# A change to a kernel

A Trainium2 kernel in raw Bass. Each change is traced through the code before it is run; then its result is given, and at the end why.

## The inputs

From the reference program:

~~~python
D_MODEL = 1024
BATCH = 1
SEQ = 256
DEPTH = 2
GRID_W = 64
CTX_LEN = 256
D_FF = ((8 * D_MODEL // 3 + 255) // 256) * 256
HALF_STEP = 0.5
N_MOD = 9
RMS_EPS = 1e-6
NEG_INF = -1e30
CONV_CH = D_MODEL // 4
CONV_K = 3
POOL_CH = D_MODEL // 4
POOL_WINDOWS = (2, 4, 8, 16)
POOL_GROUP = POOL_CH // 4
NA_HEAD_DIM = 64
NA_CH = D_MODEL // 2
NA_HEADS = NA_CH // NA_HEAD_DIM
NA_KH_MAX = 8
NA_KW = 16
NA_QC = 16
NA_KB = NA_QC + NA_KW - 1
D_MIX = CONV_CH + POOL_CH + NA_CH
OFF_B = CONV_CH
OFF_C = 2 * CONV_CH
OFF_P = 3 * CONV_CH
OFF_Q = 3 * CONV_CH + POOL_CH
OFF_K = OFF_Q + NA_CH
OFF_V = OFF_K + NA_CH
D_IN = OFF_V + NA_CH
DEPTH_2 = 1
D_MIX_2 = D_MODEL
RET_HEADS = 4
RET_DK = 128
RET_DV = 128
RET_CHUNK = 128
NSA_HEADS = 8
NSA_KV_GROUPS = 2
NSA_HPG = NSA_HEADS // NSA_KV_GROUPS
NSA_DH = 64
CMP_LEN = 32
CMP_STRIDE = 16
CMP_HID = 256
SEL_BLOCK = 64
SEL_TOPN = 16
WINDOW = 512
Q_BLOCK = 128
FORCED_SCORE = 1e9
ROPE_THETA = 10000.0
PEER_HEADS = 8
PEER_NKEYS = 128
def setup_inputs(seed=0):
    out = dict(first_inputs(seed))
    for name, value in second_inputs(seed + 1).items():
        if name != "x":
            out[name + "_2"] = value
    return out
def setup_inputs(seed=0):
    import zlib
    import numpy as np
    out = dict(_drawn_inputs(seed))
    spreads = {}
    factors = {'b_mod': 3.187,
     'norm_g': 4.059,
     'rpb': 8.0,
     'b_ada_2': 3.094,
     'g_norm_mix_2': 7.786,
     'pe_cmp_k_2': 8.0,
     'pe_cmp_v_2': 7.004,
     'w_cmp_k1_2': 3.443,
     'b_cmp_k1_2': 8.0,
     'w_cmp_k2_2': 3.182,
     'b_cmp_v1_2': 41.377,
     'g_norm_ffn_2': 6.626,
     'g_norm_final_2': 7.736}
    for name, (base, spread) in spreads.items():
        noise = np.random.default_rng([zlib.crc32(name.encode()), seed]).standard_normal(out[name].shape)
        drawn = base * np.exp(spread * noise) if base else spread * noise
        out[name] = __import__('jax').numpy.asarray(drawn.astype(out[name].dtype))
    for name, factor in factors.items():
        out[name] = (out[name] * factor).astype(out[name].dtype)
    return out
~~~

## The kernel

This version passes the check below. Parts that the changes do not touch are left out, as marked.

~~~python
from contextlib import ExitStack
import numpy as np
import concourse.bass as bass
from concourse import mybir
F32 = mybir.dt.float32
F32R = mybir.dt.float32r
U32 = mybir.dt.uint32
ALU = mybir.AluOpType
ACT = mybir.ActivationFunctionType
AX = mybir.AxisListType.X
P = 128
D = 1024
KT = D // P
S = 256
# ... lines 15 to 31 left out
CH_B, CH_C, CH_POOL, CH_Q, CH_K = 2, 4, 6, 8, 12
NA_H, DH = 8, 64
GRID = 64
BIAS_ROWS = 6
R_Q, R_K, N_Q, N_KC, N_KS, N_KW, N_VC, R_G = 0, 4, 8, 12, 13, 14, 15, 16
# ... lines 37 to 39 left out
NSA_H, NSA_G = 8, 2
CMP_LEN, CMP_STRIDE = 32, 16
NCB = (S - CMP_LEN) // CMP_STRIDE + 1
PH, TOPK, NK = 8, 16, 128
# ... lines 44 to 46 left out
    at = 0
# ... lines 48 to 57 left out
    at = 0
# ... lines 59 to 66 left out
        self.sem, self.base = sem, base
    def at(self, n):
        return n + self.base
class Signal:
    def __init__(self, ctx, nc, name):
        self.sem = ctx.enter_context(nc.semaphore(name))
        self.base = 0
    def at(self, n):
        return n + self.base
    def passed(self, n):
        self.base += n
    def take(self, n):
        span = Span(self.sem, self.base)
        self.base += n
        return span
class Stream:
    def __init__(self, ctx, nc, segments):
        self.nc, self.segments = nc, segments
        self.ring = ctx.enter_context(nc.sbuf_tensor("weight_ring", [P, NS, UNIT], F32))
        self.hi = ctx.enter_context(nc.sbuf_tensor("weight_hi", [P, 2, UNIT], F32R))
        self.lo = ctx.enter_context(nc.sbuf_tensor("weight_lo", [P, 2, UNIT], F32R))
# ... lines 88 to 91 left out
        self.total = sum(n for _, n in segments)
        self.g0 = 0
    def take(self, n):
        view = Units(self, self.g0)
        self.g0 += n
        return view
# ... lines 98 to 121 left out
    def chunk(self, pe, c, j, out, x, n=KT, ready=None, before=0):
        for i in range(2):
            w_hi, w_lo = self.half(pe, c, j, i)
            for kt in range(KT // 2 * i, min(KT // 2 * (i + 1), n)):
# ... lines 126 to 128 left out
                last = product(self.nc, out, [((w_hi[:, b], w_lo[:, b]), x(kt))], start=(kt == 0), stop=(kt == n - 1))
            last.then_inc(self.used, 1)
    def load(self, eng, lo, hi):
        hi = min(hi, self.total)
# ... lines 133 to 150 left out
class Units(Stream):
    def __init__(self, stream, g0):
        self.nc, self.segments, self.total, self.g0 = stream.nc, stream.segments, stream.total, g0
        self.ring, self.hi, self.lo = stream.ring, stream.hi, stream.lo
        self.loaded, self.rounded, self.split, self.used = stream.loaded, stream.rounded, stream.split, stream.used
    def pair(self, pe, outs, x, ready):
        nc = self.nc
        for kt in range(KT):
# ... lines 159 to 163 left out
            for j in range(2):
                last = product(nc, outs[j], [((w[j][0][:, b], w[j][1][:, b]), x(kt))], start=(kt == 0), stop=(kt == KT - 1))
# ... lines 166 to 168 left out
def product(nc, out, pairs, start=True, stop=True):
# ... lines 170 to 182 left out
class Chip:
    def __init__(self, ctx, nc, dram):
        def sb(name, shape, dt=F32):
            return ctx.enter_context(nc.sbuf_tensor(name, shape, dt))
# ... lines 187 to 189 left out
        self.bank = [ctx.enter_context(nc.psum_tensor(f"bank{b}", [P, 512], F32)) for b in range(8)]
# ... lines 191 to 208 left out
        self.evicted, self.biased, self.x2_there = sig("evicted"), sig("biased"), sig("x2_there")
# ... lines 210 to 212 left out
        self.product, self.copied, self.added = sig("product"), sig("copied"), sig("added")
# ... lines 214 to 230 left out
        self.scored, self.scores_read, self.maxed = sig("scored"), sig("scores_read"), sig("maxed")
        self.exped, self.probs, self.turned = sig("exped"), sig("probs"), sig("turned")
        self.moved, self.mixed = sig("moved"), sig("mixed")
    def keep_warm(self, pe, bank, n):
        for _ in range(n):
            self.nc.tensor.matmul(self.bank[bank][:, 0:P], self.ones[:, :], self.ident[:, :], start=True, stop=True)
    def col(self, name, at=0, n=None):
        lo, size = COLS[name]
        return self.cols[:, lo + at:lo + (size if n is None else at + n)]
    def take(self, ctx, width, words):
        sb = lambda name, shape, dt: ctx.enter_context(self.nc.sbuf_tensor(f"{name}_{width}", shape, dt))
        self.hi, self.lo = sb("operand_hi", [P, KT, width], F32R), sb("operand_lo", [P, KT, width], F32R)
        self.arena, self.words = sb("arena", [P, words], F32), words
    def take_more(self, ctx, name, words=0, **more):
        sb = lambda n, shape, dt: ctx.enter_context(self.nc.sbuf_tensor(f"{n}_{name}", shape, dt))
# ... lines 246 to 249 left out
    def part(self, at, *shape):
        n = int(np.prod(shape))
        if at < self.words:
            assert at + n <= self.words
            flat = self.arena[:, at:at + n]
        else:
            flat = self.extension[:, at - self.words:at - self.words + n]
        if len(shape) == 1:
            return flat
        if len(shape) == 2:
            return flat.rearrange("p (a b) -> p a b", b=shape[1])
        return flat.rearrange("p (a b c) -> p a b c", b=shape[1], c=shape[2])
A_X, A_H, A_RSTD = 0, 4096, 8192
A_Y = A_H
A_WORDS = A_RSTD + 1024
A_U = A_WORDS
A_V = A_U + 8192
# ... lines 267 to 273 stand in the diff
A_GATE = A_ACC + 2 * 1024
A_FFN = A_GATE + 2 * T2 - A_WORDS
def in_order(eng, signal, instruction):
    signal.passed(1)
    instruction.then_inc(signal.sem, 1)
    eng.wait_ge(signal.sem, signal.base)
class OldNorm:
    def __init__(self, chip, x, h, root, rstd, gain, shift, groups, width, split=True):
        self.chip, self.x, self.h, self.root, self.rstd = chip, x, h, root, rstd
        self.gain, self.shift, self.groups, self.t = gain, shift, groups, width
        self.split = split
    def scalar(self, act):
# ... lines 286 to 289 left out
        for kt in range(KT):
# ... lines 291 to 296 left out
        for kt in range(KT):
# ... lines 298 to 305 left out
        for kt in range(KT):
# ... lines 307 to 314 left out
        for kt in range(KT):
# ... lines 316 to 325 left out
        for kt in range(KT):
# ... lines 327 to 329 left out
        for kt in range(KT):
# ... lines 331 to 346 left out
class Norm:
    def __init__(self, chip, x, h, gain, shift, groups, after=None, first=0, spare=3, adds=KT - 2):
        self.chip, self.x, self.h, self.gain, self.shift = chip, x, h, gain, shift
        self.groups, self.width, self.after, self.first, self.spare = groups, groups[-1][1], after, first, spare
        self.hi, self.lo = chip.hi, chip.lo
# ... lines 352 to 354 left out
        self.squared, self.summed = chip.squared.take(KT), chip.summed.take(1)
        self.gathered = chip.gathered.take(0 if self.by_sums else adds)
        self.rooted, self.inverted, self.rstd_there = chip.rooted.take(1), chip.inverted.take(1), chip.rstd_there.take(1)
        n = KT * len(groups)
        self.scaled, self.h_ready, self.split_in = chip.scaled.take(n), chip.h_ready.take(n), chip.split_in.take(KT)
        self.blocks = self.width // P
    def warm(self, act):
        at = self.warm_at
# ... lines 363 to 376 left out
        for kt in (range(KT) if self.by_sums else (0, KT - 1)):
# ... lines 378 to 411 left out
        lo, hi = self.groups[g]
# ... lines 413 to 418 left out
        for kt in range(KT):
# ... lines 420 to 425 left out
        lo, hi = self.groups[g]
# ... lines 427 to 433 left out
        for kt in range(KT):
# ... lines 435 to 439 left out
class DoubleNorm(Norm):
    def __init__(self, chip, x, h, after, first, final_gain):
# ... lines 442 to 444 left out
        self.ratio = chip.ratio.take(1)
        self.x2_there = chip.x2_there.take(KT)
# ... lines 447 to 489 left out
class Start:
    def __init__(self, chip, stream, norm):
        self.chip, self.norm = chip, norm
# ... lines 493 to 497 left out
        self.table, self.loaded_x, self.silued = chip.table.take(16), chip.loaded_x.take(16), chip.silued.take(1)
        self.first_summed, self.copied, self.turned = chip.first_summed.take(self.n), chip.copied.take(self.n), chip.turned.take(self.n)
    def sync(self, sp):
        chip, d = self.chip, self.chip.dram
# ... lines 502 to 506 left out
        chip, nc, d = self.chip, self.chip.nc, self.chip.dram
# ... lines 508 to 520 left out
    def tensor(self, pe):
        chip, nc = self.chip, self.chip.nc
        def turn(l):
            pe.wait_ge(self.copied.sem, self.copied.at(l + 1))
# ... lines 525 to 531 left out
        for l in range(self.n):
            pe.wait_ge(chip.mod_first[l % self.slots].sem, 16 * (l // self.slots + 1))
            if l >= 2:
                pe.wait_ge(self.copied.sem, self.copied.at(l - 1))
# ... lines 536 to 544 left out
    def scalar(self, act):
        chip, nc = self.chip, self.chip.nc
# ... lines 547 to 552 left out
        for kt in range(KT):
            self.norm.square(act, kt)
        self.norm.root(act)
        for l in range(self.n):
# ... lines 557 to 559 left out
            nc.scalar.activation(self.sums[0:2, l % 2, :], chip.bank[l % 2][0:2, 0:256], ACT.Copy)\
                .then_inc(self.copied.sem, 1)
# ... lines 562 to 564 left out
        chip, nc = self.chip, self.chip.nc
# ... lines 566 to 576 left out
class Modulation:
    def __init__(self, chip, first, n, groups, early=0):
        self.chip, self.first, self.n, self.groups, self.early = chip, first, n // 2, groups, early
# ... lines 580 to 583 left out
        self.hi, self.lo = chip.extra["mod_hi"], chip.extra["mod_lo"]
        self.loaded = [s.take(32 * (self.n // 2)) for s in chip.mod_loaded]
        self.stepped = chip.mod_step.take(self.steps * self.n)
        self.rounded, self.halved, self.summed = (s.take(self.n) for s in (chip.mod_rounded, chip.mod_split, chip.mod_summed))
# ... lines 588 to 594 left out
    def gpsimd(self, pool):
        c, nc = self.chip, self.chip.nc
        def take(i, j):
            d = 2 * i + j
            pool.wait_ge(self.rounded.sem, self.rounded.at(d + 1))
            if d:
                pool.wait_ge(self.summed.sem, self.summed.at(d))
            n = 512 * self.groups
            nc.gpsimd.tensor_tensor(self.lo[:, 0:n], self.flat(j), self.hi[:, 0:n].bitcast(F32), ALU.subtract)\
                .then_inc(self.halved.sem, 1)
        for i in range(self.n // 2 - 1):
            for j in range(2):
                pool.wait_ge(self.stepped.sem, self.stepped.at(self.steps * (2 * i + j + 1)))
                self.load(pool, i + 1, j)
                take(i, j)
        for j in range(2):
            take(self.n // 2 - 1, j)
# ... lines 612 to 621 left out
        for kt in (2 * quarter, 2 * quarter + 1):
# ... lines 623 to 688 left out
def norm1(chip, layer, i, width, after=None, first=0, spare=3):
# ... lines 690 to 695 left out
    part = ([P, max(HIDDEN), T2], F32R)
    mod = ([P, 1024], F32R)
    chip.take_more(ctx, name, A_FFN, hidden_hi=part, hidden_lo=part, mod_hi=mod, mod_lo=mod)
class Ffn:
    def __init__(self, chip, stream, layer, which, norm, work=None, finish=None, gate_first=False, mixed_in=None):
        self.chip, self.layer, self.which, self.norm, self.t = chip, layer, which, norm, norm.width
        self.work, self.finish, self.gate_first, self.mixed_in = work, finish, gate_first, mixed_in
        self.x = chip.part(A_X, KT, T2)
        self.hi, self.lo = chip.hi, chip.lo
        self.hid_hi, self.hid_lo = chip.extra["hidden_hi"], chip.extra["hidden_lo"]
        self.gate_buf = chip.part(A_GATE, 2, T2)
        self.units = stream.take(FFN_UNITS)
        self.ffn_step, self.silu_done, self.gated = chip.ffn_step.take(2 * FT), chip.silu_done.take(FT), chip.gated.take(FT)
        self.added = chip.added.take(3 * KT)
# ... lines 710 to 724 left out
        chip, units, work, t = self.chip, self.units, self.work, self.t
# ... lines 726 to 757 left out
        chip, nc, units, work, t = self.chip, self.chip.nc, self.units, self.work, self.t
# ... lines 759 to 787 left out
        chip, nc, units, work, t = self.chip, self.chip.nc, self.units, self.work, self.t
# ... lines 789 to 830 left out
class MixIn:
    def __init__(self, chip, stream, layer, last, norm, ffn):
        self.chip, self.layer, self.last, self.norm, self.ffn = chip, layer, last, norm, ffn
        self.hi, self.lo = chip.hi, chip.lo
        self.u, self.v = chip.part(A_U, 16, T2), chip.part(A_V, 4, 512)
        self.bias = chip.part(A_BIAS, NA_H * BIAS_ROWS * GRID)
        self.width = [S if last and n < CH_K else T2 for n in range(16)]
        self.units = stream.take(20)
        self.table, self.evicted, self.biased = chip.table.take(48), chip.evicted.take(20), chip.biased.take(1)
    def sync(self, sp):
        chip, d = self.chip, self.chip.dram
# ... lines 842 to 848 left out
    def gpsimd(self, pool):
        chip, nc = self.chip, self.chip.nc
        pool.wait_ge(self.table.sem, self.table.at(48))
        pool.wait_ge(self.evicted.sem, self.evicted.at(4))
        for half in range(2):
            b = self.bias[half * GRID:(half + 1) * GRID, :].rearrange("p (r k) -> p r k", k=GRID)
            lo, hi = b[:, :, 0:GRID - 16], b[:, :, 16:GRID]
            in_order(pool, chip.pool_step, nc.gpsimd.affine_select(
                out=lo, in_=lo, compare_op=ALU.is_ge, fill=NEG, base=8,
                pattern=[[0, NA_H * BIAS_ROWS], [1, GRID - 16]], channel_multiplier=-1))
            last = nc.gpsimd.affine_select(
                out=hi, in_=hi, compare_op=ALU.is_ge, fill=NEG, base=7 - 16,
                pattern=[[0, NA_H * BIAS_ROWS], [-1, GRID - 16]], channel_multiplier=1)
# ... lines 862 to 865 left out
    def tensor(self, pe):
        chip, nc, units, hi, lo = self.chip, self.chip.nc, self.units, self.hi, self.lo
# ... lines 868 to 878 left out
        for n in range(4):
            for i in range(2):
                w = units.half(pe, 0, 16 + n, i)
                for tt in range(4):
                    q, kt = slice(tt * P, (tt + 1) * P), 2 * n + i
                    mm = product(nc, chip.bank[4 + tt][:, :], [((hi[:, kt, q], lo[:, kt, q]), w)],
                                 start=(kt == 0), stop=(kt == KT - 1))
                mm.then_inc(units.used, 1)
    def scalar(self, act):
        chip, nc, units = self.chip, self.chip.nc, self.units
# ... lines 889 to 896 left out
        for n in range(4):
            units.round(act, 0, 18 + n)
        act.wait_ge(units.used, units.used_at(19))
        for tt in range(4):
            nc.scalar.activation(self.v[:, tt, :], chip.bank[4 + tt][:, :], ACT.Copy).then_inc(self.evicted.sem, 1)
    def vector(self, dve):
        self.norm.invert(dve)
        self.norm.operands(dve)
        for n in range(20):
            self.units.subtract(dve, 0, n + 2)
class Mix:
    def __init__(self, chip, layer, last, mix_in):
# ... lines 909 to 929 stand in the diff
        chip, nc, layer, u, y, ng, t = self.chip, self.chip.nc, self.layer, self.u, self.y, self.ng, self.t
        eng = nc.gpsimd
        step = lambda ins: in_order(pool, chip.pool_step, ins)
        z, acc, tmp = self.z, self.acc, self.tmp
        evicted = self.mix_in.evicted
        step(eng.memset(z, 0.0))
        pool.wait_ge(evicted.sem, evicted.at(CH_POOL + 2))
        for b in range(2):
            uu = lambda n: u[:, n + b, 0:t].rearrange("p (g s) -> p g s", s=S)
            w = lambda k: chip.col("conv_w", (layer * 3 + k) * 2 + b, 1)
            step(eng.tensor_tensor(z[:, :, 1:S + 1], uu(CH_C), uu(0), ALU.mult))
            step(eng.tensor_scalar(acc, z[:, :, 0:S], w(0), None, ALU.mult))
# ... lines 942 to 946 left out
        for b in range(2):
# ... lines 948 to 952 left out
            for n in range(2 + 2 * b):
                gap, at = 1 << n, (2 << n) - 1
                step(eng.tensor_tensor(dst[:, :, at:wide], src[:, :, at:wide], src[:, :, at - gap:wide - gap], ALU.add))
                src, dst = dst, src
                if n >= 2 * b:
                    half, lo = n - 2 * b, 8 + gap - 1
                    q = slice(64 * half, 64 * half + 64)
                    inv = chip.extra["pool_inv"][q, b, :].unsqueeze(1).to_broadcast([64, ng, S])
                    step(eng.tensor_tensor(out[q, :, :], src[q, :, lo:lo + S], inv, ALU.mult))
            step(eng.tensor_tensor(out, out, vv, ALU.subtract))
        eng.sem_inc(self.mixed.sem, 1)
    def tensor(self, pe):
# ... lines 965 to 979 stand in the diff
            if w >= 2:
                pe.wait_ge(self.copied.sem, self.copied.at(w - 1))
            for kt in range((keys(g)[1] - keys(g)[0]) // P):
                mm = nc.tensor.transpose(chip.bank[2 + w % 2][:, kt * P:(kt + 1) * P],
# ... lines 984 to 1011 stand in the diff
                                  start=True, stop=True)
        mm.then_inc(self.product.sem, 1)
    def scalar(self, act):
        chip, nc, items, keys = self.chip, self.chip.nc, self.items, self.keys
        y, sc, pt, t = self.y, self.sc, self.pt, self.t
        def exps(w):
            g, h, qt = items[w]
            n = keys(g)[1] - keys(g)[0]
            act.wait_ge(self.maxed.sem, self.maxed.at(w + 1))
            nc.scalar.activation(sc[:, w % 4, 0:n], sc[:, w % 4, 0:n], ACT.Exp, bias=chip.nmax[:, w % 4:w % 4 + 1],
                                 accum_out=chip.rsum[:, w % 4:w % 4 + 1]).then_inc(self.exped.sem, 1)
# ... lines 1023 to 1040 stand in the diff
        for w in range(len(items)):
# ... lines 1042 to 1051 stand in the diff
    def vector(self, dve):
        chip, nc, items, keys = self.chip, self.chip.nc, self.items, self.keys
        sc, bias = self.sc, self.bias
# ... lines 1055 to 1061 stand in the diff
            if g == 0:
                r0 = (2 - 2 * qt) * GRID
                nc.vector.scalar_tensor_tensor(s[:, 0:S], bank[:, 0:S], 0.125, bias[:, h, r0:r0 + S], ALU.mult, ALU.add)
                nc.vector.tensor_scalar(s[:, S:T2], bank[:, S:T2], 0.125, None, ALU.mult)\
                    .then_inc(self.scores_read.sem, 1)
            else:
                nc.vector.tensor_scalar(s[:, 0:n], bank[:, 0:n], 0.125, None, ALU.mult)\
                    .then_inc(self.scores_read.sem, 1)
            dve.wait_ge(self.scores_read.sem, self.scores_read.at(w + 1))
            nc.vector.tensor_reduce(chip.nmax[:, w % 4:w % 4 + 1], s[:, 0:n], AX.X, ALU.max, negate=True)\
                .then_inc(self.maxed.sem, 1)
        def normalise(w):
            g, h, qt = items[w]
            n = keys(g)[1] - keys(g)[0]
# ... lines 1076 to 1078 left out
            nc.vector.tensor_scalar(sc[:, w % 4, 0:n], sc[:, w % 4, 0:n], r, None, ALU.mult).then_inc(self.probs.sem, 1)
# ... lines 1080 to 1086 left out
class AddProduct:
    def __init__(self, chip, stream, x, y, gate, groups, mix=None):
        self.chip, self.x, self.y, self.gate, self.groups, self.mix = chip, x, y, gate, groups, mix
        self.hi, self.lo, self.t = chip.hi, chip.lo, groups[-1][1]
        self.units = stream.take(KT)
        self.copied, self.split_in, self.added = chip.copied.take(KT), chip.split_in.take(KT), chip.added.take(KT)
# ... lines 1093 to 1098 left out
        chip, units, t = self.chip, self.units, self.t
# ... lines 1100 to 1105 left out
    def scalar(self, act):
# ... lines 1107 to 1109 left out
        for kt in range(KT):
            nc.scalar.activation(self.hi[:, kt, 0:t], self.y[:, kt, 0:t], ACT.Copy).then_inc(self.copied.sem, 1)
# ... lines 1112 to 1117 left out
    def vector(self, dve):
        chip, nc, units, t = self.chip, self.chip.nc, self.units, self.t
        for kt in range(KT):
            dve.wait_ge(self.copied.sem, self.copied.at(kt + 1))
# ... lines 1122 to 1144 left out
B_SC, B_PTS, B_PTC = B_HID + 128, B_HID + 128 + 2048, B_HID + 128 + 2048 + 1536
# ... lines 1146 to 1155 left out
class Proj:
    def __init__(self, chip, stream, norm):
        self.chip, self.norm = chip, norm
        norm.hi, norm.lo = self.hi, self.lo = chip.hi, chip.lo
# ... lines 1160 to 1164 left out
        self.units = stream.take(28)
        self.table, self.evicted = chip.table.take(80), chip.evicted.take(N_PROJ // 2)
# ... lines 1167 to 1177 left out
    def tensor(self, pe):
        chip, nc, units, hi, lo = self.chip, self.chip.nc, self.units, self.hi, self.lo
# ... lines 1180 to 1188 left out
        for i, width in enumerate((512, 2 * P + 24)):
            for n in range(4):
                for m in range(2):
                    w_hi, w_lo = units.half(pe, 0, N_PROJ + 4 * i + n, m)
                    for tt in range(2):
                        q, kt = slice(tt * P, (tt + 1) * P), 2 * n + m
                        mm = product(nc, chip.bank[2 + 2 * i + tt][:, 0:width],
                                     [((hi[:, kt, q], lo[:, kt, q]), (w_hi[:, 0:width], w_lo[:, 0:width]))],
                                     start=(kt == 0), stop=(kt == KT - 1))
                    mm.then_inc(units.used, 1)
    def scalar(self, act):
        chip, nc, units, u = self.chip, self.chip.nc, self.units, self.u
# ... lines 1201 to 1229 left out
    at, n = TAB[name]
    return chip.part(B_TAB + at, *(shape or (n,)))
def stage_rope(chip):
    nc, u = chip.nc, chip.part(B_U, N_PROJ, S)
    pairs = [(n, min(n + 2, ROPE_ALL)) for n in range(0, ROPE_ALL, 2)]
    with nc.Block() as block:
        @block.tensor
        def _(pe):
            for k, (lo, hi) in enumerate(pairs):
                perm = table(chip, "perm128" if lo < ROPE_WIDE else "perm64")
                mm = nc.tensor.matmul(chip.bank[k][:, 0:(hi - lo) * S], perm,
                                      u[:, lo:hi, :].rearrange("p a b -> p (a b)"), start=True, stop=True)
                mm.then_inc(chip.turned.sem, 1)
        @block.vector
        def _(dve):
# ... lines 1245 to 1255 left out
def stage_retention(chip):
# ... lines 1257 to 1262 left out
    with nc.Block() as block:
        @block.tensor
        def _(pe):
            def scores(h):
                if h >= 2:
                    pe.wait_ge(chip.probs.sem, chip.probs.at(h - 1))
                q, k, b = u[:, R_Q + h, :], u[:, R_K + h, :], chip.bank[h % 2]
                nc.tensor.matmul(b[:, 0:S], k[:, 0:P], q, start=True, stop=True)
                nc.tensor.matmul(b[:, S:384], k[:, P:S], q[:, P:S], start=True, stop=True).then_inc(chip.scored.sem, 1)
            scores(0)
            for h in range(RET_H):
                if h + 1 < RET_H:
                    scores(h + 1)
# ... lines 1276 to 1278 left out
                nc.tensor.matmul(o[:, P:S], rv[:, 1, h * P:(h + 1) * P], sr[:, h % 2, S:384], start=False, stop=True)\
                    .then_inc(chip.product.sem, 1)
            pe.wait_ge(chip.copied.sem, chip.copied.at(2))
# ... lines 1282 to 1289 left out
        def _(act):
            nc.scalar.activation(u[:, R_G:R_G + RET_H, :], u[:, R_G:R_G + RET_H, :], ACT.Silu).then_inc(chip.silu_done.sem, 1)
            for n, part in enumerate(halves):
                act.wait_ge(chip.product.sem, chip.product.at(2 * n + 2))
                nc.scalar.activation(ry[:, part], chip.bank[2 + n][:, :], ACT.Copy).then_inc(chip.copied.sem, 1)
# ... lines 1295 to 1301 left out
        def _(dve):
            for h in range(RET_H):
                dve.wait_ge(chip.scored.sem, chip.scored.at(h + 1))
                if h >= 2:
                    dve.wait_ge(chip.product.sem, chip.product.at(h - 1))
# ... lines 1307 to 1309 left out
            dve.wait_ge(chip.copied.sem, chip.copied.at(2))
# ... lines 1311 to 1320 left out
    for sig, n in ((chip.scored, 4), (chip.probs, 4), (chip.product, 4), (chip.copied, 2), (chip.summed, 4),
                   (chip.squared, 1), (chip.rooted, 1), (chip.scaled, 1), (chip.silu_done, 1)):
        sig.passed(n)
def stage_compress(chip):
# ... lines 1325 to 1335 left out
    sc = s_c[:, :, 0:NCB]
    with nc.Block() as block:
        @block.vector
        def _(dve):
# ... lines 1340 to 1355 left out
            dve.wait_ge(chip.scored.sem, chip.scored.at(1))
            for qt in range(2):
                for g in range(2):
                    last = nc.vector.scalar_tensor_tensor(
                        s_c[:, 8 * qt + g:8 * qt + 8:2, 0:NCB],
                        chip.bank[6 + g][:, 64 * qt:64 * qt + 64].rearrange("p (h n) -> p h n", n=16)[:, :, 0:NCB], 0.125,
                        add[:, qt, 0:NCB].unsqueeze(1).to_broadcast([P, 4, NCB]), ALU.mult, ALU.add)
            in_order(dve, chip.dve_step, last)
            in_order(dve, chip.dve_step, nc.vector.tensor_reduce(top, sc, AX.X, ALU.max))
            nc.vector.tensor_tensor(sc, sc, top.unsqueeze(2).to_broadcast([P, 16, NCB]), ALU.subtract).then_inc(chip.maxed.sem, 1)
            dve.wait_ge(chip.exped.sem, chip.exped.at(1))
            for qt in range(2):
                last = nc.vector.tensor_tensor(s_c[:, 8 * qt:8 * qt + 8, 0:NCB], s_c[:, 8 * qt:8 * qt + 8, 0:NCB],
                                               mask01[:, qt, 0:NCB].unsqueeze(1).to_broadcast([P, 8, NCB]), ALU.mult)
            in_order(dve, chip.dve_step, last)
            in_order(dve, chip.dve_step, nc.vector.tensor_reduce(tot, sc, AX.X, ALU.add))
# ... lines 1372 to 1375 left out
            nc.vector.tensor_tensor(sc, sc, tot.unsqueeze(2).to_broadcast([P, 16, NCB]), ALU.mult).then_inc(chip.probs.sem, 1)
        @block.tensor
        def _(pe):
            pe.wait_ge(chip.gated.sem, chip.gated.at(1))
            for n in range(2):
                for m in range(2):
                    for j in range(16):
                        mm = nc.tensor.matmul(chip.bank[2 * n + m][:, 0:2 * NCB], w1[n][:, j, m * P:(m + 1) * P],
                                              blk[n][:, j, :], start=(j == 0), stop=(j == 15))
                    mm.then_inc(chip.product.sem, 1)
            pe.wait_ge(chip.silu_done.sem, chip.silu_done.at(4))
            for g in range(2):
# ... lines 1388 to 1390 left out
                for m in range(2):
                    mm = nc.tensor.matmul(chip.bank[5][0:NCB, 64 * g:64 * g + 64], hid[1][:, m, g * NCB:(g + 1) * NCB],
                                          w2[1][:, m, :], start=(m == 0), stop=(m == 1))
            mm.then_inc(chip.product.sem, 1)
            pe.wait_ge(chip.copied.sem, chip.copied.at(1))
            for qt in range(2):
                for hh in range(NSA_H):
                    po, n = 64 * (hh % 2), 4 * qt + hh // 2
                    mm = nc.tensor.matmul(chip.bank[6 + hh % 2][:, n * 16:n * 16 + NCB], u[po:po + 64, N_Q + hh // 2, qt * P:(qt + 1) * P],
                                          kc[po:po + 64, 0:NCB], start=True, stop=True)
            mm.then_inc(chip.scored.sem, 1)
            pe.wait_ge(chip.probs.sem, chip.probs.at(1))
            for hh in range(NSA_H):
                for qt in range(2):
                    n = 2 * hh + qt
                    mm = nc.tensor.matmul(chip.bank[n // 4][0:NCB, (n % 4) * P:(n % 4 + 1) * P], s_c[:, 8 * qt + hh, 0:NCB],
                                          chip.ident[:, :], start=True, stop=True)
            mm.then_inc(chip.turned.sem, 1)
        @block.scalar
        def _(act):
            for n in range(2):
                for m in range(2):
                    act.wait_ge(chip.product.sem, chip.product.at(2 * n + m + 1))
                    nc.scalar.activation(hid[n][:, m, :], chip.bank[2 * n + m][:, 0:2 * NCB], ACT.Gelu_apprx_tanh,
                                         bias=chip.col(("b_cmp_k", "b_cmp_v")[n], m, 1)).then_inc(chip.silu_done.sem, 1)
            act.wait_ge(chip.product.sem, chip.product.at(5))
            nc.scalar.activation(kc[:, 0:NCB], chip.bank[4][:, 0:NCB], ACT.Copy)
            nc.scalar.activation(vc[0:NCB, :, :].rearrange("p a b -> p (a b)"), chip.bank[5][0:NCB, 0:P], ACT.Copy).then_inc(chip.copied.sem, 1)
            act.wait_ge(chip.maxed.sem, chip.maxed.at(1))
            nc.scalar.activation(sc, sc, ACT.Exp).then_inc(chip.exped.sem, 1)
# ... lines 1421 to 1423 left out
    for sig, n in ((chip.gated, 1), (chip.scored, 1), (chip.maxed, 1), (chip.exped, 1), (chip.probs, 1), (chip.product, 5),
                   (chip.silu_done, 4), (chip.copied, 1), (chip.turned, 1)):
        sig.passed(n)
def stage_sparse(chip):
    nc = chip.nc
    u, vs, y = chip.part(B_U, N_PROJ, S), chip.part(B_VS, 2, S), chip.part(B_Y, KT, S)
    sc, pts, ptc = chip.part(B_SC, 4, 2, S), chip.part(B_PTS, 2, 2, 384), chip.part(B_PTC, NSA_H, S)
    vc, causal = chip.part(B_C + 304, 2, 64), table(chip, "causal")
    items = [(hh, qt) for hh in range(NSA_H) for qt in range(2)]
    with nc.Block() as block:
        @block.tensor
        def _(pe):
            def scores(w):
                hh, qt = items[w]
                po, nk = 64 * (hh % 2), P * (qt + 1)
                if w >= 2:
                    pe.wait_ge(chip.scores_read.sem, chip.scores_read.at(w - 1))
                for br, chunk in enumerate((N_KS, N_KW)):
                    mm = nc.tensor.matmul(chip.bank[w % 2][:, br * S:br * S + nk], u[po:po + 64, N_Q + hh // 2, qt * P:(qt + 1) * P],
                                          u[po:po + 64, chunk, 0:nk], start=True, stop=True)
                mm.then_inc(chip.scored.sem, 1)
            def transposes(w):
                hh, qt = items[w]
                pe.wait_ge(chip.probs.sem, chip.probs.at(w + 1))
                if w >= 2:
                    pe.wait_ge(chip.copied.sem, chip.copied.at(w - 1))
                for br in range(2):
                    for kt in range(qt + 1):
                        mm = nc.tensor.transpose(chip.bank[2 + w % 2][:, (2 * br + kt) * P:(2 * br + kt + 1) * P],
                                                 sc[:, w % 4, br, kt * P:(kt + 1) * P], chip.ident[:, :])
                mm.then_inc(chip.turned.sem, 1)
            def values(hh):
                g = hh % 2
                pe.wait_ge(chip.copied.sem, chip.copied.at(2 * hh + 2))
                if hh >= 2:
                    pe.wait_ge(chip.moved.sem, chip.moved.at(hh - 1))
                o = chip.bank[4 + hh % 2][64 * g:64 * g + 64, :]
                for br in range(2):
                    v = slice(br * P + g * 64, br * P + g * 64 + 64)
                    nc.tensor.matmul(o[:, 0:S], vs[:, 0, v], pts[:, hh % 2, br, 0:S], start=(br == 0), stop=False)
                    nc.tensor.matmul(o[:, P:S], vs[:, 1, v], pts[:, hh % 2, br, S:384], start=False, stop=False)
                nc.tensor.matmul(o[:, 0:S], vc[0:NCB, g, :], ptc[0:NCB, hh, :], start=False, stop=True).then_inc(chip.product.sem, 1)
            for w in range(3):
                scores(w)
            for w in range(len(items)):
                if w + 3 < len(items):
                    scores(w + 3)
                transposes(w)
                if w >= 2 and w % 2 == 0:
                    values(w // 2 - 1)
            values(NSA_H - 1)
        @block.scalar
        def _(act):
            def exps(w):
                hh, qt = items[w]
                nk = P * (qt + 1)
                act.wait_ge(chip.maxed.sem, chip.maxed.at(w + 1))
                for br in range(2):
                    last = nc.scalar.activation(sc[:, w % 4, br, 0:nk], sc[:, w % 4, br, 0:nk], ACT.Exp,
                                                bias=chip.nmax4[:, w % 4, br:br + 1], accum_out=chip.rsum4[:, w % 4, br:br + 1])
                last.then_inc(chip.exped.sem, 1)
            def copies(w):
                hh, qt = items[w]
                act.wait_ge(chip.turned.sem, chip.turned.at(w + 1))
                if hh >= 2:
                    act.wait_ge(chip.product.sem, chip.product.at(hh - 1))
                src = chip.bank[2 + w % 2][:, :].rearrange("p (b k) -> p b k", b=2)
                nc.scalar.activation(pts[:, hh % 2, :, P * qt:P * qt + P * (qt + 1)], src[:, :, 0:P * (qt + 1)], ACT.Copy)\
                    .then_inc(chip.copied.sem, 1)
            def move(hh):
                po = 64 * (hh % 2)
                act.wait_ge(chip.product.sem, chip.product.at(hh + 1))
                nc.scalar.activation(y[po:po + 64, 4 + hh // 2, :], chip.bank[4 + hh % 2][po:po + 64, 0:S], ACT.Copy)\
                    .then_inc(chip.moved.sem, 1)
            exps(0)
            exps(1)
            for w in range(len(items)):
# ... lines 1501 to 1503 left out
                if w >= 3 and w % 2 == 1:
                    move(w // 2 - 1)
            move(NSA_H - 1)
        @block.vector
        def _(dve):
            def scale(w):
                hh, qt = items[w]
                nk = P * (qt + 1)
                s = sc[:, w % 4, :, 0:nk]
                dve.wait_ge(chip.scored.sem, chip.scored.at(w + 1))
                if w >= 4:
                    dve.wait_ge(chip.turned.sem, chip.turned.at(w - 3))
                nc.vector.scalar_tensor_tensor(s, chip.bank[w % 2][:, :].rearrange("p (b k) -> p b k", b=2)[:, :, 0:nk], 0.125,
                                               causal[:, S - nk:S].unsqueeze(1).to_broadcast([P, 2, nk]), ALU.mult, ALU.add)\
                    .then_inc(chip.scores_read.sem, 1)
                dve.wait_ge(chip.scores_read.sem, chip.scores_read.at(w + 1))
                nc.vector.tensor_reduce(chip.nmax4[:, w % 4, :], s, AX.X, ALU.max, negate=True).then_inc(chip.maxed.sem, 1)
            def normalise(w):
                hh, qt = items[w]
                nk = P * (qt + 1)
                s, r = sc[:, w % 4, :, 0:nk], chip.rsum4[:, w % 4, :]
                dve.wait_ge(chip.exped.sem, chip.exped.at(w + 1))
                in_order(dve, chip.dve_step, nc.vector.reciprocal(r, r))
                in_order(dve, chip.dve_step, nc.vector.tensor_tensor(r, r, chip.gates[:, qt, 3 * hh + 1:3 * hh + 3], ALU.mult))
# ... lines 1528 to 1535 left out
    for sig in (chip.scored, chip.scores_read, chip.maxed, chip.exped, chip.probs, chip.turned, chip.copied):
        sig.passed(n)
    chip.product.passed(NSA_H)
    chip.moved.passed(NSA_H)
class Scores:
    def __init__(self, chip, stream, norm):
        self.chip, self.norm = chip, norm
        self.hi, self.lo = chip.hi, chip.lo
        self.keys = chip.part(E_KEYS, 16 * NK)
        self.q, self.s = chip.part(E_Q, 16, S), chip.part(E_SC, 2, 16, NK)
        self.units = stream.take(16)
        self.table, self.evicted, self.scored = chip.table.take(16), chip.evicted.take(8), chip.scored.take(1)
    def sync(self, sp):
        sp.dma_start(self.keys, self.chip.dram["subkeys"]).then_inc(self.table.sem, 16)
# ... lines 1550 to 1552 left out
    def tensor(self, pe):
        chip, nc, units, q, keys = self.chip, self.chip.nc, self.units, self.q, self.keys
# ... lines 1555 to 1565 left out
        for tt in range(2):
            for n in range(16):
                mm = nc.tensor.matmul(chip.bank[4 * tt + n // 4][:, (n % 4) * NK:(n % 4 + 1) * NK],
                                      q[:, n, tt * P:(tt + 1) * P], keys[:, n * NK:(n + 1) * NK], start=True, stop=True)
        mm.then_inc(self.scored.sem, 1)
    def scalar(self, act):
        chip, nc, units, q = self.chip, self.chip.nc, self.units, self.q
# ... lines 1573 to 1585 left out
        act.wait_ge(self.scored.sem, self.scored.at(1))
# ... lines 1587 to 1602 left out
def stage_retrieve(chip):
# ... lines 1604 to 1621 left out
    with nc.Block() as block:
        @block.gpsimd
        def _(pool):
# ... lines 1625 to 1634 left out
        def _(dve):
# ... lines 1636 to 1646 left out
            def best(values, index, source, spare, lo=0, hi=0):
                both = list(zip(values, index, source, spare))
# ... lines 1649 to 1711 left out
        def _(act):
# ... lines 1713 to 1726 left out
        def _(pe):
# ... lines 1728 to 1737 left out
            for tt in range(2):
                pe.wait_ge(chip.probs.sem, chip.probs.at(tt + 1))
                for n in range(3):
                    mm = nc.tensor.transpose(chip.bank[tt][:, n * P:(n + 1) * P], slots[:, n, :], chip.ident[:, :])
                mm.then_inc(chip.turned.sem, 1)
# ... lines 1743 to 1750 left out
def stage_experts(chip, stream):
# ... lines 1752 to 1755 left out
    with nc.Block() as block:
        @block.sync
        def _(sp):
            stream.load_ahead(sp, 2 * steps)
        @block.tensor
        def _(pe):
            def down(c, j, at):
                stream.chunk(pe, c, j, chip.bank[at][:, 0:S], lambda kt: (chip.hi[:, kt, :], chip.lo[:, kt, :]))
            def up(c, j, k, at, first=False, last=False):
                pe.wait_ge(chip.gated.sem, chip.gated.at(k + 1))
                for half in range(2):
                    w = stream.half(pe, c, j, half)
                    for tt in range(2):
                        q = slice(tt * P, (tt + 1) * P)
                        mm = product(nc, chip.bank[4 + 2 * tt + half][:, :], [((g_hi[:, at, q], g_lo[:, at, q]), w)],
                                     start=first, stop=last)
                    mm.then_inc(stream.used, 1)
# ... lines 1773 to 1787 left out
        def _(act):
# ... lines 1789 to 1800 left out
        def _(dve):
# ... lines 1802 to 1823 left out
def stage_finish(chip, out):
# ... lines 1825 to 1828 left out
    with nc.Block() as block:
        @block.scalar
        def _(act):
            for n in range(4):
                nc.scalar.activation(o[:, n // 2, (n % 2) * 512:(n % 2 + 1) * 512], chip.bank[4 + n][:, :], ACT.Copy)\
                    .then_inc(chip.copied.sem, 1)
        @block.tensor
        def _(pe):
            pe.wait_ge(chip.copied.sem, chip.copied.at(4))
            for kt in range(KT):
                for tt in range(2):
                    mm = nc.tensor.transpose(chip.bank[kt // 2][:, (kt % 2) * S + tt * P:(kt % 2) * S + (tt + 1) * P],
                                             o[:, tt, kt * P:(kt + 1) * P], chip.ident[:, :])
                mm.then_inc(chip.turned.sem, 1)
        @block.vector
        def _(dve):
# ... lines 1845 to 1848 left out
    chip.copied.passed(4)
    chip.turned.passed(KT)
    with nc.Block() as block:
# ... lines 1852 to 1855 left out
        def _(sp):
# ... lines 1857 to 1859 left out
def run(nc, stages):
    with nc.Block() as block:
        @block.sync
        def _(sp):
# ... lines 1864 to 1866 left out
        def _(pool):
# ... lines 1868 to 1870 left out
        def _(pe):
# ... lines 1872 to 1874 left out
        def _(act):
# ... lines 1876 to 1878 left out
        def _(dve):
            for stage in stages:
                stage.vector(dve)
def build(nc, dram, out):
    with ExitStack() as ctx:
        chip = Chip(ctx, nc, dram)
# ... lines 1885 to 1890 left out
        with ExitStack() as first:
            chip.take(first, T2, A_WORDS)
# ... lines 1893 to 1926 left out
        with ExitStack() as second:
            chip.take(second, S, B_WORDS)
# ... lines 1929 to 1943 left out
def _layout(inp):
# ... lines 1945 to 1983 left out
    rpb = np.zeros((LAYERS, NA_H, 7, 2 * GRID - 1), inp["rpb"].dtype)
    rpb[..., GRID - 16:GRID + 15] = inp["rpb"][:, :, 4:11, :]
    t = np.stack([rpb[..., GRID - 1 - q:2 * GRID - 1 - q] for q in range(GRID)], axis=1)
    a["rel_bias"] = np.concatenate([t[:, :, :, 1:7], t[:, :, :, 0:6]], axis=1).reshape(LAYERS, P, NA_H * BIAS_ROWS * GRID)
# ... lines 1988 to 2038 left out
    ok = np.stack([(CMP_STRIDE * n[None, :] + CMP_LEN - 1 <= q[:, None] + P * qt) & (n[None, :] < NCB) for qt in range(2)], axis=1)
# ... lines 2040 to 2055 left out
~~~

## The check

Each version is built for the chip and then run in the instruction-level simulator with its race detector on. The run must end, and the outputs must be finite and agree with the reference within bounds. A version can fail by a data race, a semaphore race, a deadlock, NaN or inf, wrong values, a read of memory that it has not written, or a refusal by the build. The simulator fills memory that was never written with NaN and refuses most reads of bytes that still belong to an earlier tile.

## Change 1, to the kernel above

~~~diff
--- before.py
+++ after.py
@@ -267,7 +267,7 @@
 A_BIAS = A_V + 2048
 A_SC = A_BIAS + NA_H * BIAS_ROWS * GRID
 A_PT = A_SC + 2048
-A_POOL = A_PT + 2048
+A_POOL = A_PT + 4096
 A_MIXER = A_POOL + 2048 - A_WORDS
 A_MOD = A_WORDS
 A_ACC = A_MOD + 4 * MOD_UNIT
@@ -909,21 +909,25 @@
         self.chip, self.layer, self.mix_in = chip, layer, mix_in
         self.u, self.v, self.y = chip.part(A_U, 16, T2), chip.part(A_V, 4, 512), chip.part(A_Y, KT, T2)
         self.bias = chip.part(A_BIAS, NA_H, BIAS_ROWS * GRID)
-        self.sc, self.pt = chip.part(A_SC, 4, 512), chip.part(A_PT, 2, 4, S)
+        self.sc, self.pt = chip.part(A_SC, 4, 512), chip.part(A_PT, 8, 4 * P)
         self.ng = ng = 1 if last else 2
         self.t = ng * S
         self.z = chip.part(A_POOL, ng, S + 2)
         self.acc, self.tmp = chip.part(A_POOL + 544, ng, S), chip.part(A_POOL + 1088, ng, S)
         self.wide = S + 16
         self.a, self.c = chip.part(A_POOL, ng, self.wide), chip.part(A_POOL + 544, ng, self.wide)
-        self.items = [(g, h, qt) for g in range(ng) for h in range(NA_H) for qt in range(2)]
+        self.items = [(g, 2 * hp + j, qt) for g in range(ng) for hp in range(NA_H // 2) for qt in range(2) for j in range(2)]
         n = len(self.items)
         self.scored, self.scores_read, self.maxed, self.exped, self.probs, self.turned, self.copied = (
             s.take(n) for s in (chip.scored, chip.scores_read, chip.maxed, chip.exped, chip.probs, chip.turned, chip.copied))
-        self.product, self.moved, self.mixed = chip.product.take(n // 2 + 1), chip.moved.take(n // 2), chip.mixed.take(1)
+        self.product, self.moved, self.mixed = chip.product.take(n // 4 + 1), chip.moved.take(n // 4), chip.mixed.take(1)
         self.y_there = chip.y_there.take(2)
     def keys(self, g):
         return (0, T2) if g == 0 else (S, T2)
+    def score_bank(self, w):
+        return (0, 1, 6, 7)[w % 4]
+    def turned_probs(self, n, j, kt):
+        return self.pt[:, 4 * (n % 2) + kt, :].rearrange("p (j q) -> p j q", j=2)[:, j, :]
     def sync(self, sp):
         pass
     def gpsimd(self, pool):
@@ -965,15 +969,16 @@
         chip, nc, items, keys = self.chip, self.chip.nc, self.items, self.keys
         u, v, y, sc, pt, t = self.u, self.v, self.y, self.sc, self.pt, self.t
         evicted = self.mix_in.evicted
-        def scores(w):
-            g, h, qt = items[w]
-            lo, hi = keys(g)
-            po, q0 = 64 * (h % 2), g * S + qt * P
-            if w >= 2:
-                pe.wait_ge(self.scores_read.sem, self.scores_read.at(w - 1))
-            nc.tensor.matmul(chip.bank[w % 2][:, 0:hi - lo], u[po:po + 64, CH_Q + h // 2, q0:q0 + P],
-                             u[po:po + 64, CH_K + h // 2, lo:hi], start=True, stop=True)\
-                .then_inc(self.scored.sem, 1)
+        def scores(n):
+            if n >= 2:
+                pe.wait_ge(self.scores_read.sem, self.scores_read.at(2 * n - 2))
+            for w in (2 * n, 2 * n + 1):
+                g, h, qt = items[w]
+                lo, hi = keys(g)
+                po, q0 = 64 * (h % 2), g * S + qt * P
+                nc.tensor.matmul(chip.bank[self.score_bank(w)][:, 0:hi - lo], u[po:po + 64, CH_Q + h // 2, q0:q0 + P],
+                                 u[po:po + 64, CH_K + h // 2, lo:hi], start=True, stop=True)\
+                    .then_inc(self.scored.sem, 1)
         def transposes(w):
             g, h, qt = items[w]
             pe.wait_ge(self.probs.sem, self.probs.at(w + 1))
@@ -984,28 +989,29 @@
                                          sc[:, w % 4, kt * P:(kt + 1) * P], chip.ident[:, :])
             mm.then_inc(self.turned.sem, 1)
         def values(n):
-            g, h, _ = items[2 * n]
-            po = 64 * (h % 2)
-            pe.wait_ge(self.copied.sem, self.copied.at(2 * n + 2))
+            pe.wait_ge(self.copied.sem, self.copied.at(4 * n + 4))
             if n >= 2:
                 pe.wait_ge(self.moved.sem, self.moved.at(n - 1))
+            g, _, _ = items[4 * n]
             nkt = (keys(g)[1] - keys(g)[0]) // P
             for kt in range(nkt):
-                mm = nc.tensor.matmul(chip.bank[4 + n % 2][po:po + 64, 0:S],
-                                      v[:, kt + 4 - nkt, h * DH:(h + 1) * DH], pt[:, n % 2, kt, :],
-                                      start=(kt == 0), stop=(kt == nkt - 1))
+                for j in range(2):
+                    h = items[4 * n + j][1]
+                    mm = nc.tensor.matmul(chip.bank[4 + n % 2][64 * j:64 * j + 64, 0:S],
+                                          v[:, kt + 4 - nkt, h * DH:(h + 1) * DH], self.turned_probs(n, j, kt),
+                                          start=(kt == 0), stop=(kt == nkt - 1))
             mm.then_inc(self.product.sem, 1)
         pe.wait_ge(evicted.sem, evicted.at(16))
-        for w in range(3):
-            scores(w)
+        scores(0)
         pe.wait_ge(evicted.sem, evicted.at(20))
+        scores(1)
         for w in range(len(items)):
-            if w + 3 < len(items):
-                scores(w + 3)
             transposes(w)
-            if w >= 2 and w % 2 == 0:
-                values(w // 2 - 1)
-        values(len(items) // 2 - 1)
+            if w % 2 and w // 2 + 2 < len(items) // 2:
+                scores(w // 2 + 2)
+            if w >= 5 and w % 4 == 1:
+                values(w // 4 - 1)
+        values(len(items) // 4 - 1)
         pe.wait_ge(self.mixed.sem, self.mixed.at(1))
         for b in range(2):
             mm = nc.tensor.matmul(chip.bank[6 + b][:, 0:t], chip.extra["pool_w"][:, b, :], y[:, 2 + b, 0:t],
@@ -1023,18 +1029,18 @@
         def copies(w):
             g, h, qt = items[w]
             nkt = (keys(g)[1] - keys(g)[0]) // P
-            n = w // 2
+            n = w // 4
             act.wait_ge(self.turned.sem, self.turned.at(w + 1))
             if n >= 2:
                 act.wait_ge(self.product.sem, self.product.at(n - 1))
-            nc.scalar.activation(pt[:, n % 2, 0:nkt, qt * P:(qt + 1) * P],
+            at = S * (w % 2) + P * qt
+            nc.scalar.activation(pt[:, 4 * (n % 2):4 * (n % 2) + nkt, at:at + P],
                                  chip.bank[2 + w % 2][:, 0:nkt * P].rearrange("p (k q) -> p k q", q=P), ACT.Copy)\
                 .then_inc(self.copied.sem, 1)
         def move(n):
-            g, h, _ = items[2 * n]
-            po = 64 * (h % 2)
+            g, h, _ = items[4 * n]
             act.wait_ge(self.product.sem, self.product.at(n + 1))
-            nc.scalar.activation(y[po:po + 64, 4 + h // 2, g * S:(g + 1) * S], chip.bank[4 + n % 2][po:po + 64, 0:S],
+            nc.scalar.activation(y[:, 4 + h // 2, g * S:(g + 1) * S], chip.bank[4 + n % 2][:, 0:S],
                                  ACT.Copy).then_inc(self.moved.sem, 1)
         exps(0)
         exps(1)
@@ -1042,10 +1048,10 @@
             if w + 2 < len(items):
                 exps(w + 2)
             copies(w)
-            if w >= 3 and w % 2 == 1:
-                move(w // 2 - 1)
-        move(len(items) // 2 - 1)
-        act.wait_ge(self.product.sem, self.product.at(len(items) // 2 + 1))
+            if w >= 6 and w % 4 == 2:
+                move(w // 4 - 1)
+        move(len(items) // 4 - 1)
+        act.wait_ge(self.product.sem, self.product.at(len(items) // 4 + 1))
         for b in range(2):
             nc.scalar.activation(y[:, 2 + b, 0:t], chip.bank[6 + b][:, 0:t], ACT.Copy,
                                  scale=chip.col("pool_scale", self.layer * 2 + b, 1)).then_inc(self.y_there.sem, 1)
@@ -1055,7 +1061,7 @@
         def scale(w):
             g, h, qt = items[w]
             n = keys(g)[1] - keys(g)[0]
-            s, bank = sc[:, w % 4, :], chip.bank[w % 2]
+            s, bank = sc[:, w % 4, :], chip.bank[self.score_bank(w)]
             dve.wait_ge(self.scored.sem, self.scored.at(w + 1))
             if w >= 4:
                 dve.wait_ge(self.turned.sem, self.turned.at(w - 3))
~~~

### Trace

1. Hunks in order.
   - `A_POOL = A_PT + 4096`: the probability area doubles, and `A_POOL` and `A_MIXER` move up 2048 words.
   - `Mix.__init__`: `pt` becomes `(8, 4 * P)`. Items go head pair, then `qt`, then `j`. `product` takes n//4+1 and `moved` takes n//4. `score_bank` and `turned_probs` are new.
   - PE `scores(n)`: two items per call, banks 0, 1, 6, 7, wait on `scores_read`.
   - PE `values(n)`: two heads into banks 4/5, waits on `copied` and `moved`; the PE loop is re-ordered.
   - ACT `copies` and `move`: new `pt` indices, 128-partition move, new trip conditions and final `product` wait.
   - DVE `scale`: bank from `score_bank`.

2. Layout. `chip.part(A_PT, 8, 4 * P)` is 8·512 = 4096 words, and `A_POOL` starts 4096 words after `A_PT`, so `pt` ends where the pool scratch begins. `A_MIXER` follows `A_POOL`. The extension is 8192+2048+3072+2048+4096+2048 = 21504 words, or 86016 bytes. It was 77824. With the 36864-byte arena and operands of 2·16384 bytes this gives 155648 bytes. The weight ring's `NS` and `UNIT`, the columns, and the constants `MOD_UNIT` and `HIDDEN` that size the FFN extension and the two `hidden` tensors beside it are left out, so the total cannot be formed. Growth is 8 KiB per partition.

3. Items. For n=0: w=0..3 are (0,0,0), (0,1,0), (0,0,1), (0,1,1). Thus j = w%2, qt = (w//2)%2, and a group of four is one head pair. With ng=2 there are 32 items and 8 groups; with ng=1, 16 and 4. g changes at w=16, a group boundary.

4. `pt` indexing. `copies(w)` writes rows `4 * (n % 2)` to `+ nkt`, columns `at = S * (w % 2) + P * qt`. w=0 goes to 0:128, w=1 to 256:384, w=2 to 128:256, w=3 to 384:512. `turned_probs(n, j, kt)` splits 512 as `(j q)` with j=2, giving 256j to 256j+256 of the same row. All four parts are written before `copied.at(4 * n + 4)`. For g=1, nkt=2, `v` rows are 2 and 3 and `pt` rows 0 and 1 of the slot: keys 256 to 511, matching `keys(1)`. Both sides of the copy are [128, nkt, 128].

5. Score banks. `scores(n)` with n even writes 0 and 1, with n odd 6 and 7. The previous user of its banks is n-2, items 2n-4 and 2n-3. It waits `scores_read.at(2 * n - 2)`, reached when `scale(2n-3)` has read. n=2 waits for 2; n=15 waits for 28, meaning item 27, and item 27 is in bank 7. `scale` picks the same bank by w%4. Could banks 6 and 7 still hold V being evicted? `scores(1)` follows `evicted.at(20)`, which covers the four V evictions from banks 4 to 7. `scores(0)` touches only 0 and 1 after 16, as do the Q and K rows it reads.

6. Row tiles. Heads j=0 and j=1 now run back to back at partitions 0 and 64, different row tiles. The Trainium skill (PSUM) forbids different row tiles in one bank at once. w=0 goes to bank 0 and w=1 to bank 1, w=2 to 6 and w=3 to 7. A given bank always gets the same row tile, so that clash does not arise.

7. Interleaved groups in `values`. For kt=0, j=0 starts partitions 0:64 and j=1 starts 64:128 of the same bank; later kt accumulate. Does the second `start` clear the first's bits? The Trainium skill (PSUM) states that the zero region is the bank times the quadrants written, and that groups in different quadrants of a bank are independent. 0:64 is quadrants 0 and 1, 64:128 is 2 and 3. Heads are `items[4 * n + j][1]` = 2hp+j, right for `v`. `product` is incremented on the last matmul only, and the tensor-engine page says matmuls complete in program order, so both halves are finished.

8. `move(n)` reads all 128 partitions of bank 4+n%2 into `y[:, 4 + h // 2]` with h=2hp. Partition half j equals head parity, the same place as before. `values(n)` for n>=2 waits `moved.at(n - 1)`, that is `move(n-2)`, the previous reader of that bank.

9. `pt` reuse. `copies(w)` with n=w//4>=2 waits `product.at(n - 1)`, so `values(n-2)` is complete. Slot n%2 is therefore free.

10. PE progress. Sequence: `scores(0)`, `scores(1)`, t0, t1, scores(2), t2, t3, scores(3), t4, t5, scores(4), values(0), and so on. Before t1 only items 0 to 3 have scores, where the old loop had issued item 4. The DVE loop that places `scale` against `normalise` is left out. ACT runs `exps(w + 2)` before `copies(w)`, so it needs items two ahead: at w=1 item 3 is there; at w=2 item 4 is issued after t1; at w=3 item 5. A DVE loop two ahead is fed. One that put `scale(4)` before `normalise(1)` would wait on scores(2), behind t1, for ever. No printed line shows such an order. `scale(w)` also waits `turned.at(w - 3)`, transposes w-4, satisfied two ahead.

11. ACT and PE against each other. `values(0)` at w=5 waits `copied` 4; t5 had already waited `copied.at(4)`, so it does not block. `move(0)` at ACT w=6 follows `copies(6)`, which needs t6; t6 follows `values(0)` and needs `copied` 5 and probs 7. `scale(8)` needs scores(4), issued after t5. Middle trip n=3: values(3) at w=17, move(3) at w=18, no cycle. `copies(4n+8)` needs values(n), issued at w=4n+5, earlier than t(4n+8).

12. Tail, 32 items. In-loop values at w=5..29 give n=0..6, then `values(7)`. In-loop moves at w=6..30 give 0..6, then `move(7)`. `scores` reaches n=15 at w=27. For 16 items: values 0..2 then 3; moves 0..2 then 3; scores reaches 7 at w=11. `product` gets 8 plus the pool matmul, the final wait is 9, and the take is 9; `moved` takes 8 and gets 8. `AddProduct` receives `mix`, and its waits are left out.

13. Pool matmul writes banks 6 and 7, now also score banks. Their last readers are `scale(30)` and `scale(31)`. DVE waits `scores_read` for each, `normalise` then raises `probs`, and PE waited `probs.at(32)` in t31. That orders the write after the reads.

14. Weighing. Every printed count, bank and slot closes. Open are the SBUF total (8 KiB more), the hidden DVE lookahead and the hidden waits in `AddProduct`; none shows a fault. The riskiest new access is the second score pair in banks 6 and 7, closed by `evicted.at(20)` at the start and `scores_read.at(2 * n - 2)` afterwards. The forecast is a pass, with a hang or lack of space as the residual risks.

Verdict before the run: it passes the check (chance of passing: 82 in 100).

### Result

The version passed the check. It also gave the right result on a Trainium2 chip.

## Why change 1 passed

A near version failed with a data race:

~~~text
PsumBankConflict: PSUM bank conflict (core 0): Activation READ(bank6) and the earlier PE WRITE(bank6) both use PSUM bank 6, partitions 0-31, and nothing orders them: the earlier instruction is PE instruction #2470 and engine Activation is only synchronized with PE instructions through #2467.
Prior Instruction I-3796 :  PE Matmult out=[dt.float32@bank6_set:[[512, 128], [1, 512]]] in=[dt.float32@extension_mixer0_set+6144:[[21504, 64], [1, 512]], dt.float32@extension_mixer0_set+4224:[[21504, 64], [1, 128]]] start_tensor_calc=True stop_tensor_calc=True tile_size=(64, 128) tile_position=(0, 0)  update:S[scored]++1
[cut]
~~~

From that version to this one:

~~~diff
--- before.py
+++ after.py
@@ -1004,6 +1004,6 @@
         pe.wait_ge(evicted.sem, evicted.at(16))
         scores(0)
+        pe.wait_ge(evicted.sem, evicted.at(20))
         scores(1)
-        pe.wait_ge(evicted.sem, evicted.at(20))
         for w in range(len(items)):
             transposes(w)
~~~

The easiest place to break is the first write to banks 6 and 7. `score_bank` sends items 2 and 3 there, while MixIn puts its four V products in `chip.bank[4 + tt]` and ACT evicts them with the four increments that bring `evicted` from 16 to 20. PE may therefore issue `scores(0)`, in banks 0 and 1, after `evicted.at(16)`, but `scores(1)` must follow `evicted.at(20)`.

The near version issued `scores(1)` before that wait. Its message names a PE write of bank 6 with operands at +6144 (12·512, chunk `CH_K`) and +4224 (8·512+128, chunk `CH_Q` at `qt` 1). That is item 2. The Activation read is likely the V eviction with `tt` 2, since the message prints no operands for it.

The deciding rule is in the message and on the skill's PSUM page: two engines on one bank and quadrant must be ordered. The near version on a chip: not run; by that page the access could collide.

Before the change, scores used only `chip.bank[w % 2]`, so three could precede the wait. Later reuse of the four banks is held by `scores_read.at(2 * n - 2)`, and the pool product in banks 6 and 7 by `probs.at(32)`. Interleaved heads in `values` write different quadrants, so neither `start` clears the other's bits.

The trace in hindsight. The forecast was right. Step 5 decided it: it asked whether banks 6 and 7 could still hold V and closed that with `evicted.at(20)`, the wait whose place separates the two versions. The recount agrees, including 21504 words, which the near version's message also shows, and 28 for the last `scores` call. Steps 2, 10 and 12 left three doubts on left-out lines. The build settles the space; the ended run settles the Vector loop's lookahead; and the clean race check with right values settles the waits in `AddProduct` for the simulator.

To carry over. When a change spreads a stage's products over more PSUM banks, find the previous stage's last reader of each new bank and check that the first write there stands after the wait covering that reader.
